# A change to a kernel

A Trainium2 kernel in Tile. Each change is traced through the code before it is run; then its result is given, and at the end why.

## The inputs

From the reference program:

~~~python
D_MODEL = 1024
BATCH = 1
SEQ = 512
DEPTH = 2
DEC_BATCH = 8
DEC_SEQ = 8
PAST_LEN = 1024
PAGE_SIZE = 128
N_MIXERS = 2
N_LRU = (DEPTH + 1) // 2
N_ATT = DEPTH // 2
D_RNN = (3 * D_MODEL) // 2
N_BLOCKS = 16
BLOCK_W = D_RNN // N_BLOCKS
CONV_W = 4
LRU_C = 8.0
N_HEADS = 16
HEAD_DIM = D_MODEL // N_HEADS
D_ATT = N_HEADS * HEAD_DIM
WINDOWS = (128, 512, 2048)
DILATIONS = (1, 4, 16)
N_GROUPS = 3
QKV_W = 3 * N_GROUPS * D_ATT
ATT_SCALE = HEAD_DIM ** -0.5
NEG_INF = -1e30
EPS = 1e-6
kernel_name = "hybrid_rglru_dilated_swa_adaln_step"
_drawn_inputs = setup_inputs
def setup_inputs(seed: int = 0) -> dict:
    key = jax.random.key(seed)
    ks = jax.random.split(key, 32)
    nrm = lambda k, shape, s: jax.random.normal(k, shape, jnp.float32) * s
    buf_lens = [min(w, PAST_LEN) for w in WINDOWS]
    lam = jax.random.uniform(ks[20], (N_LRU, D_RNN), jnp.float32, 0.9, 0.999)
    return {
        "x_prompt": nrm(ks[0], (BATCH, SEQ, D_MODEL), 1.0),
        "x_sample": nrm(ks[1], (DEC_BATCH, DEC_SEQ, D_MODEL), 1.0),
        "state_conv": nrm(ks[2], (N_LRU, DEC_BATCH, CONV_W - 1, D_RNN), 0.5),
        "state_h": nrm(ks[3], (N_LRU, DEC_BATCH, D_RNN), 0.5),
        "cache_kv_g0": nrm(ks[4], (N_ATT, DEC_BATCH, buf_lens[0], 2, N_HEADS, HEAD_DIM), 1.0),
        "cache_kv_g1": nrm(ks[5], (N_ATT, DEC_BATCH, buf_lens[1], 2, N_HEADS, HEAD_DIM), 1.0),
        "cache_kv_g2": nrm(ks[6], (N_ATT, DEC_BATCH, buf_lens[2], 2, N_HEADS, HEAD_DIM), 1.0),
        "c_prompt": nrm(ks[7], (BATCH, D_MODEL), 1.0),
        "c_sample": nrm(ks[8], (DEC_BATCH, D_MODEL), 1.0),
        "norm_g": 1.0 + nrm(ks[9], (DEPTH, D_MODEL), 0.02),
        "ada_w": nrm(ks[10], (DEPTH, D_MODEL, 3 * D_MODEL), 0.3 * D_MODEL ** -0.5),
        "ada_b": nrm(ks[11], (DEPTH, 3 * D_MODEL), 0.02),
        "final_g": 1.0 + nrm(ks[12], (D_MODEL,), 0.02),
        "lru_w_in": nrm(ks[13], (N_LRU, D_MODEL, 2 * D_RNN), D_MODEL ** -0.5),
        "lru_conv_w": nrm(ks[14], (N_LRU, CONV_W, D_RNN), CONV_W ** -0.5),
        "lru_conv_b": nrm(ks[15], (N_LRU, D_RNN), 0.02),
        "lru_wa": nrm(ks[16], (N_LRU, N_BLOCKS, BLOCK_W, BLOCK_W), BLOCK_W ** -0.5),
        "lru_ba": nrm(ks[17], (N_LRU, D_RNN), 0.02),
        "lru_wx": nrm(ks[18], (N_LRU, N_BLOCKS, BLOCK_W, BLOCK_W), BLOCK_W ** -0.5),
        "lru_bx": nrm(ks[19], (N_LRU, D_RNN), 0.02),
        "lru_lambda": jnp.log(lam) - jnp.log1p(-lam),
        "lru_w_out": nrm(ks[21], (N_LRU, D_RNN, D_MODEL), D_RNN ** -0.5),
        "att_w_in": nrm(ks[22], (N_ATT, D_MODEL, QKV_W + D_ATT), D_MODEL ** -0.5),
        "att_w_out": nrm(ks[23], (N_ATT, D_ATT, D_MODEL), D_ATT ** -0.5),
    }
def setup_inputs(seed=0):
    import zlib
    import numpy as np
    out = dict(_drawn_inputs(seed))
    spreads = {}
    factors = {'cache_kv_g0': 3.777,
     'cache_kv_g1': 8.0,
     'cache_kv_g2': 8.0,
     'norm_g': 2.765,
     'final_g': 2.881,
     'lru_ba': 8.0,
     'lru_bx': 8.0}
    for name, (base, spread) in spreads.items():
        noise = np.random.default_rng([zlib.crc32(name.encode()), seed]).standard_normal(out[name].shape)
        drawn = base * np.exp(spread * noise) if base else spread * noise
        out[name] = __import__('jax').numpy.asarray(drawn.astype(out[name].dtype))
    for name, factor in factors.items():
        out[name] = (out[name] * factor).astype(out[name].dtype)
    return out
~~~

## The kernel

This version passes the check below. Parts that the changes do not touch are left out, as marked.

~~~python
from contextlib import ExitStack
import numpy as np
import concourse.bass as bass
import concourse.tile as tile
from concourse import mybir
from concourse._compat import with_exitstack
F32 = mybir.dt.float32
F32R = mybir.dt.float32r
AF = mybir.ActivationFunctionType
ALU = mybir.AluOpType
AX = mybir.AxisListType
PSUM = bass.MemoryType.PSUM
DRAM = bass.MemoryType.DRAM
DM = 1024
NT = 576
NP = 512
CHUNKS = ((0, 256), (256, 576))
DR = 1536
# ... lines 19 to 24 left out
S_OFF = {"g0": 0, "new": 128, "g1": 224, "g2": 736}
S_W = 1248
def shape_consts():
    neg = np.float32(-1e30)
    p = np.arange(128)
    eye = np.eye(128, dtype=np.float32)
# ... lines 31 to 34 left out
    small = np.concatenate([eye, sel], axis=1)
    r, s = p // 32, p % 32
    tabp = np.zeros((128, 1536), np.float32)
    for B in range(4):
        tq = (128 * B + 4 * s + r)[:, None]
        k0 = []
        for b in ([B - 1, B] if B else [B]):
            k0.append(128 * b + p)
        tk0 = np.concatenate(k0)[None, :]
# ... lines 44 to 54 left out
    same, tn = (c32 // 8) == b4, c32 % 8
# ... lines 56 to 65 left out
    return np.ascontiguousarray(small), np.ascontiguousarray(tab)
@with_exitstack
def kernel_body(
    ctx: ExitStack,
    tc: tile.TileContext,
    x_prompt, x_sample, state_conv, state_h, cache0, cache1, cache2,
    c_prompt, c_sample, norm_g, ada_w, ada_b, final_g,
    lru_w_in, lru_conv_w, lru_conv_b, lru_wa, lru_ba, lru_wx, lru_bx, lru_lambda, lru_w_out,
    att_w_in, att_w_out, c_small, c_tab,
    y_prompt, y_sample, p_conv, p_h, p_kv0, p_kv1, p_kv2, s_conv, s_h, s_kv0, s_kv1, s_kv2,
):
    nc = tc.nc
    V, S, G, T = nc.vector, nc.scalar, nc.gpsimd, nc.tensor
    base = ctx.enter_context(tc.tile_pool(name="base", bufs=1))
    wp = ctx.enter_context(tc.tile_pool(name="wp", bufs=2))
    ps = ctx.enter_context(tc.tile_pool(name="ps", bufs=1, space=PSUM))
    dram = ctx.enter_context(tc.tile_pool(name="dram", bufs=1, space=DRAM))
    def bank(tag, bufs, name):
        return ps.tile([128, 512], F32, name=name, tag=tag, bufs=bufs)
    mm_bank = lambda: bank("mm", 3, "mm")
    tp_bank = lambda: bank("tp", 2, "tp")
# ... lines 87 to 157 stand in the diff
        t = pool.tile([128, n], F32, name="nt")
        V.tensor_scalar(v, ms, 1.0 / DM, EPS, ALU.mult, ALU.add)
        S.activation(y, v, AF.Sqrt)
        V.reciprocal(y, y)
        V.tensor_tensor(t, y, y, ALU.mult)
# ... lines 163 to 255 stand in the diff
    l2 = lp.tile([128, 12], F32, name="l2")
    V.tensor_scalar(la, lamT, -1.0, None, ALU.mult)
    V.tensor_tensor(lz, la, lamT, ALU.max)
    S.activation(lz, lz, AF.Exp, scale=-1.0)
    V.tensor_scalar(lw, lz, 2.0, None, ALU.add)
    V.reciprocal(lw, lw)
    V.tensor_tensor(lw, lw, lz, ALU.mult)
    V.tensor_tensor(l2, lw, lw, ALU.mult)
    V.tensor_scalar(lz, l2, 1.0 / 19.0, None, ALU.mult)
    for n in (17, 15, 13, 11, 9, 7, 5, 3):
        V.scalar_tensor_tensor(lz, lz, 1.0 / n, l2, ALU.add, ALU.mult)
# ... lines 267 to 402 stand in the diff
        V.scalar_tensor_tensor(dst[:, cs], pt[:, 0:256], modT[0][:, 16 + m, 0:1], x[:, cs], ALU.mult, ALU.add)
# ... lines 404 to 451 stand in the diff
    nc.scalar.dma_start(tab, c_tab)
    tabp, tabs, hmask = tab[:, 0:1536], tab[:, 1536:2784], tab[:, 2784:3040]
    ysel, slr = tab[:, 3040:3072], tab[:, 3072:3076]
    y = ap.tile([128, 8, NT], F32, name="y")
    QB = ap.tile([128, 3, 2, 8, 32], F32, name="QB")
    G.memset(QB, 0.0)
    PT12 = [ap.tile([128, 4, 2, 128], F32, name=f"PT12{i}") for i in range(2)]
    for t in PT12:
        G.memset(t, 0.0)
    caches = (cache0, cache1, cache2)
    p_kv = (p_kv0, p_kv1, p_kv2)
    s_kv = (s_kv0, s_kv1, s_kv2)
    flip = [0]
    def evac(dst, src):
        flip[0] ^= 1
        if flip[0]:
            S.activation(dst, src, AF.Copy)
        else:
            V.tensor_copy(dst, src)
# ... lines 471 to 483 stand in the diff
        hp = 2 * hq + hpi
        q, k, tok = [], [], []
# ... lines 486 to 492 stand in the diff
                    if c == 0:
                        S.activation(dst[:, cs], pt[:, 0:256], AF.Copy, scale=0.125)
                    else:
                        order = "p (b s r) -> p b r s" if g == 0 else "p (r b s) -> p b r s"
                        evac(dst.rearrange(order, b=4, r=4)[:, 2 * half:2 * half + 2],
                             pt[:, 0:256].rearrange("p (b r s) -> p b r s", b=2, r=4))
                    if half and c == 0:
                        for e in range(2):
                            hl = 2 * hpi + e
                            V.tensor_scalar(QB[64 * e:64 * e + 64, g, hpi, :, 8 * hl:8 * hl + 8],
# ... lines 503 to 509 stand in the diff
                if c == 1:
                    k.append(dst)
                hd = slice(128 * hp, 128 * hp + 128)
                if g == 0:
                    if c == 2:
                        tp = tp_bank()
                        for b in range(4):
                            T.transpose(tp[:, 128 * b:128 * b + 128], dst[:, 128 * b:128 * b + 128], eye)
                        t = t512("tok", 5)
                        evac(t, tp)
                        tok.append(t)
                        kn = t[:, 384:512]
                    else:
                        tp = tp_bank()
                        T.transpose(tp[:, 0:128], dst[:, 384:512], eye)
                        kn = ap.tile([128, 128], F32, name="kn", tag="kn", bufs=2)
                        evac(kn, tp[:, 0:128])
                    nc.gpsimd.dma_start(p_kv0[0, 0].rearrange("t c h d -> t c (h d)")[:, c - 1, hd], kn)
                else:
                    tp = tp_bank()
                    for r in range(4):
                        T.transpose(tp[:, 128 * r:128 * r + 128], dst[:, 128 * r:128 * r + 128], eye)
                    t = t512("tok", 5)
                    evac(t, tp)
# ... lines 534 to 536 left out
                    if c == 2:
                        tok.append(t)
        return q, k, tok
    def prompt_att(hp, q, k, tok):
        PT0 = [ap.tile([128, 896], F32, name="PT0", tag="PT0", bufs=2) for _ in range(2)]
        for B in range(4):
            w0, w1 = (256 if B else 128), 32 * (B + 1)
            W = w0 + 2 * w1
            for hh in range(2):
                rows_ = slice(64 * hh, 64 * hh + 64)
                sc = sc_bank()
                T.matmul(sc[:, 0:w0], q[0][rows_, 128 * B:128 * B + 128],
                         k[0][rows_, 128 * (B + 1) - w0:128 * (B + 1)], start=True, stop=True)
                for g in (1, 2):
                    for r in range(4):
                        T.matmul(sc[32 * r:32 * r + 32, w0 + (g - 1) * w1:w0 + g * w1],
                                 q[g][rows_, 128 * B + 32 * r:128 * B + 32 * r + 32],
                                 k[g][rows_, 128 * r:128 * r + w1], start=True, stop=True, skip_group_check=True)
                p = t512("p", 2)
                nm = ap.tile([128, 3], F32, name="nm", tag="nm", bufs=4)
                V.scalar_tensor_tensor(p[:, 0:W], tabp[:, WOFF[B]:WOFF[B] + W], SLOPES[2 * hp + hh], sc[:, 0:W],
                                       ALU.mult, ALU.add)
                V.tensor_reduce(nm[:, 0:1], p[:, 0:W], axis=AX.X, op=ALU.max, negate=True)
                S.activation(p[:, 0:W], p[:, 0:W], AF.Exp, bias=nm[:, 0:1], accum_out=nm[:, 1:2])
                V.reciprocal(nm[:, 2:3], nm[:, 1:2])
                V.tensor_scalar(p[:, 0:W], p[:, 0:W], nm[:, 2:3], None, ALU.mult)
                tp = tp_bank()
                for i in range(w0 // 128):
                    T.transpose(tp[:, 128 * i:128 * i + 128], p[:, 128 * i:128 * i + 128], eye)
                for g in (1, 2):
                    T.transpose(tp[0:w1, 128 + 128 * g:256 + 128 * g], p[:, w0 + (g - 1) * w1:w0 + g * w1], eye)
                c0 = 256 * B + 128 - w0 if B else 0
# ... lines 569 to 585 left out
    def kv_new(hq, KVN):
        KVt = ap.tile([96, 2, 2, 256], F32, name="KVt", tag="KVt", bufs=1)
        for kv in range(2):
            tp = tp_bank()
            for bg in range(2):
                for hpi in range(2):
                    c0 = 256 * bg + 128 * hpi
# ... lines 593 to 600 left out
    def load_cache(g, kv, hp, b):
# ... lines 602 to 607 left out
        else:
            src = cache2[0, b, :, kv].rearrange("(s c e) h d -> e s c (h d)", s=64, e=2)
# ... lines 610 to 612 left out
    def sample_att(hq, bg, KVN, KVt):
# ... lines 614 to 655 left out
        S.activation(Sb, Sb, AF.Exp, bias=nm[:, 0:1], accum_out=nm[:, 1:2])
        V.reciprocal(nm[:, 2:3], nm[:, 1:2])
        pT = ap.tile([128, 10, 128], F32, name="pT", tag="pT", bufs=1)
        tp = tp_bank()
        T.transpose(tp[:, 0:128], Sb[:, 0:128], eye)
        T.transpose(tp[0:96, 128:256], Sb[:, 128:224], eye)
        evac(pT[:, 0], tp[:, 0:128])
        evac(pT[0:96, 1], tp[0:96, 128:256])
        for g in (1, 2):
            tp = tp_bank()
            for c in range(4):
                c0 = S_OFF[f"g{g}"] + 128 * c
                T.transpose(tp[:, 128 * c:128 * c + 128], Sb[:, c0:c0 + 128], eye)
            evac(pT[:, 4 * g - 2:4 * g + 2], tp.rearrange("p (c q) -> p c q", c=4))
        pv = pv_bank()
        T.matmul(pv[:, 0:256], pT[0:96, 1], KVt[:, 1, bg], start=True, stop=False, skip_group_check=True)
        for hpi in range(2):
            cs = slice(128 * hpi, 128 * hpi + 128)
            vr = load_cache(0, 1, 2 * hq + hpi, 4 * bg)
            for b in range(4):
                T.matmul(pv[32 * b:32 * b + 32, cs], pT[:, 0, 32 * b:32 * b + 32], vr[:, b],
                         start=False, stop=False, skip_group_check=True)
            for g in (1, 2):
                vr = [load_cache(g, 1, 2 * hq + hpi, 4 * bg + b) for b in range(4)]
                for c in range(4):
                    for b in range(4):
                        T.matmul(pv[32 * b:32 * b + 32, cs], pT[:, 4 * g - 2 + c, 32 * b:32 * b + 32], vr[b][:, c],
                                 start=False, stop=(g == 2 and c == 3 and hpi == 1), skip_group_check=True)
        ym = ap.tile([128, 256], F32, name="ym", tag="ym", bufs=2)
        V.scalar_tensor_tensor(ym, pv[:, 0:256], nm[:, 2:3], hmask, ALU.mult, ALU.mult)
        tp = tp_bank()
        for hpi in range(2):
            T.matmul(tp[:, 32 * hpi:32 * hpi + 32], ym[:, 128 * hpi:128 * hpi + 128], ysel, start=True, stop=True)
        ys = y[:, 2 * hq:2 * hq + 2, NP + 32 * bg:NP + 32 * bg + 32]
# ... lines 690 to 698 left out
    for m in range(8):
        split(y[:, m], hH[:, m], hL[:, m])
    att.close()
    fp = ctx.enter_context(tc.tile_pool(name="fin", bufs=1))
    fg = fp.tile([128, DM], F32, name="fg")
    nc.scalar.dma_start(fg, final_g.rearrange("(o d) -> o d", o=1).broadcast_to([128, DM]))
    yt = fp.tile([128, 5, DM], F32, name="ytok")
    for m in range(8):
        W = load_w(att_w_out[0, :, 128 * m:128 * (m + 1)], 8)
        xr = fp.tile([128, NT], F32, name="xr1", tag="xr1", bufs=2)
        nc.scalar.dma_start(xr, xs_dram[1][:, m])
        yf = fp.tile([128, NT], F32, name="yf", tag="yf", bufs=2)
        def fevac(half, pt):
            dst = yf[:, 256 * half:256 * half + 256].rearrange("p (b s r) -> p b r s", b=2, r=4)
            S.activation(dst, pt[:, 0:256].rearrange("p (b r s) -> p b r s", b=2, r=4), AF.Copy,
                         scale=modT[1][:, 16 + m, 0:1])
# ... lines 715 to 721 stand in the diff
            T.transpose(a[:, 128 * i:128 * i + 128], yf[:, 128 * i:128 * i + 128], eye)
        T.transpose(b[0:64, 0:128], yf[:, NP:], eye)
        evac(yt[:, 0:4, fs], a.rearrange("p (i f) -> p i f", i=4))
        evac(yt[0:64, 4, fs], b[0:64, 0:128])
    fs0 = fp.tile([128, 5], F32, name="fs0")
    fr = fp.tile([128, 5], F32, name="fr")
    V.memset(fs0, 1.0)
    for i in range(5):
        n = 128 if i < 4 else 64
        o = fp.tile([128, DM], F32, name="fo", tag="fo", bufs=3)
        S.activation(o[0:n], yt[0:n, i], AF.Square, accum_out=fs0[0:n, i:i + 1])
    rsqrt(fp, fs0, fr)
    for i in range(5):
        n = 128 if i < 4 else 64
        o = fp.tile([128, DM], F32, name="fo", tag="fo", bufs=3)
        V.scalar_tensor_tensor(o[0:n], yt[0:n, i], fr[0:n, i:i + 1], fg[0:n], ALU.mult, ALU.mult)
# ... lines 738 to 741 left out
_INS = ['x_prompt', 'x_sample', 'state_conv', 'state_h', 'cache_kv_g0', 'cache_kv_g1', 'cache_kv_g2',
        'c_prompt', 'c_sample', 'norm_g', 'ada_w', 'ada_b', 'final_g', 'lru_w_in', 'lru_conv_w', 'lru_conv_b',
        'lru_wa', 'lru_ba', 'lru_wx', 'lru_bx', 'lru_lambda', 'lru_w_out', 'att_w_in', 'att_w_out']
# ... lines 745 to 748 left out
def kernel(**inputs):
# ... lines 750 to 756 left out
    small, tab = shape_consts()
    for name, a in [(n, inputs[n]) for n in _INS] + [("c_small", small), ("c_tab", tab)]:
        a = _np.ascontiguousarray(a)
        arrays[f"in_{name}_dram"] = a
        args.append(nc.dram_tensor(f"in_{name}_dram", a.shape, _mybir.dt.from_np(a.dtype), kind="ExternalInput").ap())
    for i, shape in enumerate(_OUTS):
        args.append(nc.dram_tensor(f"out_{i}_dram", shape, _mybir.dt.float32, kind="ExternalOutput").ap())
# ... lines 764 to 767 left out
~~~

## The check

Each version is built for the chip and then run in the instruction-level simulator with its race detector on. The run must end, and the outputs must be finite and agree with the reference within bounds. A version can fail by a data race, a semaphore race, a deadlock, NaN or inf, wrong values, a read of memory that it has not written, or a refusal by the build. The simulator fills memory that was never written with NaN and refuses most reads of bytes that still belong to an earlier tile. Tile gives a tile its slot at its first write; tiles of one tag take their slots in the order in which the code first writes them, while other ready work may be reordered; a deadlock over slots is found when the kernel is built.

## Change 1, to the kernel above

~~~diff
--- before.py
+++ after.py
@@ -87,71 +87,112 @@
     sc_bank = lambda: bank("sc", 2, "sc")
     pv_bank = lambda: bank("pv", 1, "pv")
     small = base.tile([128, 138], F32, name="small")
-    nc.sync.dma_start(small, c_small)
     eye, sel = small[:, 0:128], small[:, 128:138]
     ones = base.tile([128, 128], F32, name="ones")
-    V.memset(ones, 1.0)
     hH = base.tile([128, 8, NT], F32R, name="hH")
     hL = base.tile([128, 8, NT], F32R, name="hL")
     modT = [base.tile([128, 24, 10], F32, name=f"mod{l}") for l in range(2)]
-    vecT = base.tile([128, 112], F32, name="vecT")
-    adabT = base.tile([128, 48], F32, name="adabT")
-    h0T = base.tile([128, 8, 12], F32, name="h0T")
-    cvT = base.tile([128, 24, 12], F32, name="cvT")
-    cT = base.tile([128, 8, 32], F32, name="cT")
     xs_dram = [dram.tile([128, 8, NT], F32, name=f"xres{l}") for l in range(2)]
+    lsm = ExitStack()
+    lsp = lsm.enter_context(tc.tile_pool(name="lsmall", bufs=1))
+    vecT = lsp.tile([128, 112], F32, name="vecT")
+    adabT = lsp.tile([128, 48], F32, name="adabT")
+    cT = lsp.tile([128, 8, 32], F32, name="cT")
+    h0T = lsp.tile([128, 8, 12], F32, name="h0T")
+    cvT = lsp.tile([128, 24, 12], F32, name="cvT")
     cw = vecT[:, 0:48].rearrange("p (k j) -> p k j", k=4)
     cb, ba, bx, lamT = (vecT[:, 48 + 12 * i:60 + 12 * i] for i in range(4))
     ng = vecT[:, 96:112].rearrange("p (l j) -> p l j", l=2)
+    def smp(ap):
+        return ap.rearrange("p (b t) -> p b t", t=8)
+    def per_batch(col):
+        return col.unsqueeze(2).broadcast_to([128, 8, 8])
     def split(x, H, L):
         S.activation(H, x, AF.Copy)
         V.tensor_tensor(L, x, H.bitcast(F32), ALU.subtract)
-    def load_w(src, kt):
+    def load_raw(src, kt):
         raw = wp.tile([128, 8, 128], F32, name="wraw", tag="wraw", bufs=3)[:, :kt]
         nc.sync.dma_start(raw, src.rearrange("(k p) c -> p k c", p=128))
+        return raw
+    def split_w(raw, kt):
         H = wp.tile([128, 8, 128], F32R, name="wH", tag="wH", bufs=2)[:, :kt]
         L = wp.tile([128, 8, 128], F32R, name="wL", tag="wL", bufs=2)[:, :kt]
         split(raw, H, L)
         return H, L
-    def project(parts, XH, XL, evac):
-        n = sum(k for _, _, k, _ in parts)
+    def load_w(src, kt):
+        return split_w(load_raw(src, kt), kt)
+    def project(parts, evac):
+        n = sum(len(p[2]) for p in parts)
         for half in range(2):
             c0, c1 = CHUNKS[half]
-            cs = slice(c0, c1)
             pt = mm_bank()[:, :c1 - c0]
             i = 0
-            for H, L, kt, k0 in parts:
-                for k in range(kt):
+            for H, L, xs in parts:
+                for k, (XH, XL) in enumerate(xs):
                     for a, b in ((H, XH), (H, XL), (L, XH)):
-                        T.matmul(pt, a[:, k], b[:, k0 + k, cs], start=(i == 0), stop=(i == 3 * n - 1))
+                        T.matmul(pt, a[:, k], b[:, c0:c1], start=(i == 0), stop=(i == 3 * n - 1))
                         i += 1
             evac(half, pt)
-    def load_rows(pool, src, n, name):
-        t = pool.tile([128, 128], F32, name=name)
-        nc.scalar.dma_start(t[0:n], src)
-        return t
-    def ada_part(pool, l, ch):
-        pt = sc_bank()
-        for q in range(4):
-            w = wp.tile([128, 8, 128], F32, name="adaw", tag="wraw", bufs=3).rearrange("p (k a) c -> p k (a c)", k=2)
-            nc.sync.dma_start(
-                w, ada_w[l, 256 * q:256 * (q + 1), 512 * ch:512 * (ch + 1)].rearrange("(k p) c -> p k c", p=128))
-            for k in range(2):
-                kt = 2 * q + k
-                j = kt % 4
-                T.matmul(pt[32 * j:32 * j + 32], cT[:, kt], w[:, k], start=(q < 2), stop=(q >= 2))
+    def project_wide(ws, xs, evacs):
+        pts = []
+        for o in range(3):
+            a = mm_bank()
+            b = sc_bank() if o < 2 else pv_bank()
+            pts.append((a[:, 0:256], b[:, 0:320]))
+        n = len(xs)
+        for k, (XH, XL) in enumerate(xs):
+            for o, (H, L) in enumerate(ws):
+                for half in range(2):
+                    c0, c1 = CHUNKS[half]
+                    for i, (a, b) in enumerate(((H, XH), (H, XL), (L, XH))):
+                        T.matmul(pts[o][half], a[:, k], b[:, c0:c1], start=(k == 0 and i == 0),
+                                 stop=(k == n - 1 and i == 2))
+        for o in range(3):
+            for half in range(2):
+                evacs[o](half, pts[o][half])
+    hX = [(hH[:, k], hL[:, k]) for k in range(8)]
+    def ada_mod(pool, l, pt, f0, f1):
         part = pool.tile([128, 512], F32, name="adap", tag="adap", bufs=1)
         V.tensor_copy(part, pt)
         mt = tp_bank()[:, 0:40].rearrange("p (f c) -> p f c", c=10)
         for f in range(4):
             T.matmul(mt[:, f], part[:, 128 * f:128 * (f + 1)], sel, start=True, stop=True)
-        fs = slice(4 * ch, 4 * ch + 4)
-        bias = adabT[:, 24 * l + 4 * ch:24 * l + 4 * ch + 4]
-        V.tensor_tensor(modT[l][:, fs], mt, bias.unsqueeze(2).broadcast_to([128, 4, 10]), ALU.add)
-        if ch in (2, 3):
-            g = ng[:, l, 4 * (ch - 2):4 * (ch - 2) + 4]
-            V.scalar_tensor_tensor(modT[l][:, fs], modT[l][:, fs], 1.0,
-                                   g.unsqueeze(2).broadcast_to([128, 4, 10]), ALU.add, ALU.mult)
+        for i, f in ((0, f0), (2, f1)):
+            bias = adabT[:, 24 * l + f:24 * l + f + 2].unsqueeze(2).broadcast_to([128, 2, 10])
+            V.tensor_tensor(modT[l][:, f:f + 2], mt[:, i:i + 2], bias, ALU.add)
+            if 8 <= f < 16:
+                g = ng[:, l, f - 8:f - 6].unsqueeze(2).broadcast_to([128, 2, 10])
+                V.scalar_tensor_tensor(modT[l][:, f:f + 2], modT[l][:, f:f + 2], 1.0, g, ALU.add, ALU.mult)
+    def ada_cols(l, f0, f1, k0, k1):
+        w = ada_w[l, 128 * k0:128 * k1].rearrange("(k p) c -> p k c", p=128)
+        if f1 == f0 + 2:
+            return [(slice(0, 4), w[:, :, 128 * f0:128 * f0 + 512])]
+        return [(slice(0, 2), w[:, :, 128 * f0:128 * f0 + 256]), (slice(2, 4), w[:, :, 128 * f1:128 * f1 + 256])]
+    def ada_part(pool, l, f0, f1, wpool=None, kstep=2):
+        pt = sc_bank()
+        ws = []
+        for k0 in range(0, 8, kstep):
+            if wpool is None:
+                w = wp.tile([128, 8, 128], F32, name="adaw", tag="wraw", bufs=3).rearrange(
+                    "p (k a) c -> p k a c", k=2)
+            else:
+                w = wpool.tile([128, kstep, 4, 128], F32, name="adaw", tag="adaw", bufs=4)
+            for fs, src in ada_cols(l, f0, f1, k0, k0 + kstep):
+                nc.sync.dma_start(w[:, :, fs].rearrange("p k a c -> p k (a c)"), src)
+            ws.append(w)
+            if f1 == f0 + 2:
+                for k in range(kstep):
+                    j = (k0 + k) % 4
+                    T.matmul(pt[32 * j:32 * j + 32], cT[:, k0 + k], w[:, k].rearrange("p a c -> p (a c)"),
+                             start=(k0 + k < 4), stop=(k0 + k >= 4))
+        if f1 != f0 + 2:
+            for a in range(2):
+                for kt in range(8):
+                    j = kt % 4
+                    T.matmul(pt[32 * j:32 * j + 32, 256 * a:256 * a + 256], cT[:, kt],
+                             ws[kt // kstep][:, kt % kstep, 2 * a:2 * a + 2].rearrange("p a c -> p (a c)"),
+                             start=(kt < 4), stop=(kt >= 4), skip_group_check=True)
+        ada_mod(pool, l, pt, f0, f1)
     def rsqrt(pool, ms, y):
         n = ms.shape[-1]
         v = pool.tile([128, n], F32, name="nv")
@@ -163,93 +204,108 @@
         V.tensor_tensor(t, t, v, ALU.mult)
         V.tensor_scalar(t, t, -0.5, 1.5, ALU.mult, ALU.add)
         V.tensor_tensor(y, y, t, ALU.mult)
-    def modulate(pool, l, kt, xn):
-        h = pool.tile([128, NT], F32, name="hmod", tag="hmod", bufs=2)
+    def token_bcast(pool, rs):
+        bcp, bcs = tp_bank(), tp_bank()
+        for i in range(5):
+            n = 128 if i < 4 else 64
+            dg = pool.tile([128, 128], F32, name="dg", tag="dg", bufs=2)
+            V.tensor_scalar(dg[0:n, 0:n], eye[0:n, 0:n], rs[0:n, i:i + 1], None, ALU.mult)
+            dst = bcp[:, 128 * i:128 * (i + 1)] if i < 4 else bcs[:, 0:64]
+            T.matmul(dst, ones[0:n], dg[0:n, 0:n], start=True, stop=True)
+        return bcp, bcs[:, 0:64]
+    def modulate(h, l, kt, xn):
         A, Bv = modT[l][:, 8 + kt], modT[l][:, kt]
         V.tensor_scalar(h[:, 0:NP], xn[:, 0:NP], A[:, 0:1], Bv[:, 0:1], ALU.mult, ALU.add)
-        hs = h[:, NP:].rearrange("p (b t) -> p b t", t=8)
-        V.tensor_tensor(hs, xn[:, NP:].rearrange("p (b t) -> p b t", t=8),
-                        A[:, 1:9].unsqueeze(2).broadcast_to([128, 8, 8]), ALU.mult)
-        V.tensor_tensor(hs, hs, Bv[:, 1:9].unsqueeze(2).broadcast_to([128, 8, 8]), ALU.add)
+        hs = smp(h[:, NP:])
+        V.tensor_tensor(hs, smp(xn[:, NP:]), per_batch(A[:, 1:9]), ALU.mult)
+        V.tensor_tensor(hs, hs, per_batch(Bv[:, 1:9]), ALU.add)
         split(h, hH[:, kt], hL[:, kt])
     start = ExitStack()
     sp = start.enter_context(tc.tile_pool(name="start", bufs=1))
     c_sb = sp.tile([16, DM], F32, name="c_sb")
-    nc.scalar.dma_start(c_sb[0:1], c_prompt)
-    nc.scalar.dma_start(c_sb[1:9], c_sample)
+    nc.sync.dma_start(c_sb[0:1], c_prompt)
+    nc.sync.dma_start(c_sb[1:9], c_sample)
+    nc.sync.dma_start(small, c_small)
+    xin = sp.tile([128, 5, DM], F32, name="xin")
+    for i in range(4):
+        nc.scalar.dma_start(xin[:, i], x_prompt[0, 128 * i:128 * (i + 1)])
+    nc.scalar.dma_start(xin[0:64, 4], x_sample.rearrange("b t d -> (b t) d"))
+    V.memset(ones, 1.0)
+    V.memset(cT, 0.0)
     csg = sp.tile([16, DM], F32, name="csg")
     S.activation(csg[0:9], c_sb[0:9], AF.Sigmoid)
     V.tensor_tensor(csg[0:9], csg[0:9], c_sb[0:9], ALU.mult)
-    V.memset(cT, 0.0)
     ct = tp_bank()
     for k in range(8):
         T.transpose(ct[:, 16 * k:16 * k + 9], csg[0:9, 128 * k:128 * (k + 1)], eye[0:9, 0:9])
     V.tensor_copy(cT[:, :, 0:9], ct[:, 0:128].rearrange("p (k c) -> p k c", c=16)[:, :, 0:9])
     rows = sp.tile([128, 128], F32, name="rows")
-    nc.scalar.dma_start(rows[0:48], lru_conv_w[0].rearrange("k (j p) -> (k j) p", p=128))
+    nc.gpsimd.dma_start(rows[0:48], lru_conv_w[0].rearrange("k (j p) -> (k j) p", p=128))
     for i, v in enumerate((lru_conv_b, lru_ba, lru_bx, lru_lambda)):
-        nc.scalar.dma_start(rows[48 + 12 * i:60 + 12 * i], v[0].rearrange("(j p) -> j p", p=128))
-    nc.scalar.dma_start(rows[96:112], norm_g.rearrange("l (j p) -> (l j) p", p=128))
-    abr = load_rows(sp, ada_b.rearrange("l (j p) -> (l j) p", p=128), 48, "abr")
+        nc.gpsimd.dma_start(rows[48 + 12 * i:60 + 12 * i], v[0].rearrange("(j p) -> j p", p=128))
+    nc.gpsimd.dma_start(rows[96:112], norm_g.rearrange("l (j p) -> (l j) p", p=128))
+    abr = sp.tile([48, 128], F32, name="abr")
+    nc.gpsimd.dma_start(abr, ada_b.rearrange("l (j p) -> (l j) p", p=128))
+    hrow = [sp.tile([96, 128], F32, name=f"hrow{i}") for i in range(4)]
+    srows = state_conv[0].rearrange("b k (j p) -> (b k j) p", p=128)
+    nc.gpsimd.dma_start(hrow[0], state_h[0].rearrange("b (j p) -> (b j) p", p=128))
+    for i in range(3):
+        nc.gpsimd.dma_start(hrow[1 + i], srows[96 * i:96 * (i + 1)])
     vt = tp_bank()
     T.transpose(vt[:, 0:112], rows[0:112], eye[0:112, 0:112])
-    T.transpose(vt[:, 128:176], abr[0:48], eye[0:48, 0:48])
+    T.transpose(vt[:, 128:176], abr, eye[0:48, 0:48])
     V.tensor_copy(vecT, vt[:, 0:112])
     V.tensor_copy(adabT, vt[:, 128:176])
-    hrow = load_rows(sp, state_h[0].rearrange("b (j p) -> (b j) p", p=128), 96, "hrow")
-    srows = state_conv[0].rearrange("b k (j p) -> (b k j) p", p=128)
-    crow = [load_rows(sp, srows[96 * i:96 * (i + 1)], 96, f"crow{i}") for i in range(3)]
-    st = tp_bank()
-    for i, rw in enumerate([hrow] + crow):
-        T.transpose(st[:, 96 * i:96 * (i + 1)], rw[0:96], eye[0:96, 0:96])
-    V.tensor_copy(h0T, st[:, 0:96].rearrange("p (b j) -> p b j", j=12))
-    V.tensor_copy(cvT, st[:, 96:384].rearrange("p (b j) -> p b j", j=12))
-    xin = sp.tile([128, 5, DM], F32, name="xin")
-    nc.scalar.dma_start(xin[:, 0:4], x_prompt[0].rearrange("(i p) d -> p i d", p=128))
-    nc.scalar.dma_start(xin[0:64, 4], x_sample.rearrange("b t d -> (b t) d"))
-    xn = sp.tile([128, 5, DM], F32, name="xn")
+    xT = sp.tile([128, 8, NT], F32, name="xT")
+    xsq = sp.tile([128, DM], F32, name="xsq")
     ssum = sp.tile([128, 5], F32, name="ssum")
     rstd = sp.tile([128, 5], F32, name="rstd")
     V.memset(ssum, 1.0)
     for i in range(5):
         n = 128 if i < 4 else 64
-        S.activation(xn[0:n, i], xin[0:n, i], AF.Square, accum_out=ssum[0:n, i:i + 1])
-    rsqrt(sp, ssum, rstd)
+        S.activation(xsq[0:n], xin[0:n, i], AF.Square, accum_out=ssum[0:n, i:i + 1])
     for i in range(5):
         n = 128 if i < 4 else 64
-        V.tensor_scalar(xn[0:n, i], xin[0:n, i], rstd[0:n, i:i + 1], None, ALU.mult)
-    xnT = sp.tile([128, 8, NT], F32, name="xnT")
+        for kq in range(2):
+            a = mm_bank()
+            for k in range(4):
+                kt = 4 * kq + k
+                T.transpose(a[:, 128 * k:128 * k + n], xin[0:n, i, 128 * kt:128 * (kt + 1)], eye[0:n, 0:n])
+            dst = xT[:, 4 * kq:4 * kq + 4, 128 * i:128 * i + n]
+            src = a.rearrange("p (k c) -> p k c", k=4)[:, :, 0:n]
+            if kq:
+                S.activation(dst, src, AF.Copy)
+            else:
+                V.tensor_copy(dst, src)
+    rsqrt(sp, ssum, rstd)
+    nc.scalar.dma_start(xs_dram[0], xT)
+    bcp, bcs = token_bcast(sp, rstd)
+    xn = sp.tile([128, 8, NT], F32, name="xn")
     for kt in range(8):
-        fs = slice(128 * kt, 128 * (kt + 1))
-        xt = sp.tile([128, NT], F32, name="xt", tag="xt", bufs=2)
-        for src, dst, e in ((xn, xnT[:, kt], 0), (xin, xt, 1)):
-            a, b = tp_bank(), pv_bank()
-            for i in range(4):
-                T.transpose(a[:, 128 * i:128 * (i + 1)], src[:, i, fs], eye)
-            T.transpose(b[:, 0:64], src[0:64, 4, fs], eye[0:64, 0:64])
-            if e:
-                S.activation(dst[:, 0:NP], a, AF.Copy)
-            else:
-                V.tensor_copy(dst[:, 0:NP], a)
-            V.tensor_copy(dst[:, NP:], b[:, 0:64])
-        nc.scalar.dma_start(xs_dram[0][:, kt], xt)
-    for ch in range(4):
-        ada_part(sp, 0, ch)
-    for kt in range(8):
-        modulate(sp, 0, kt, xnT[:, kt])
+        V.tensor_tensor(xn[:, kt, 0:NP], xT[:, kt, 0:NP], bcp, ALU.mult)
+        V.tensor_tensor(xn[:, kt, NP:], xT[:, kt, NP:], bcs, ALU.mult)
+    raw0 = []
+    for c in range(4):
+        ada_part(sp, 0, 2 * c, 8 + 2 * c, sp, 4)
+        if c == 0:
+            raw0 = [load_raw(lru_w_in[0, :, 128 * j:128 * (j + 1)], 8) for j in range(3)]
+        for kt in (2 * c, 2 * c + 1):
+            h = sp.tile([128, NT], F32, name="hmod", tag="hmod", bufs=2)
+            modulate(h, 0, kt, xn[:, kt])
+    st = tp_bank()
+    for i, rw in enumerate(hrow):
+        T.transpose(st[:, 96 * i:96 * (i + 1)], rw, eye[0:96, 0:96])
+    V.tensor_copy(h0T, st[:, 0:96].rearrange("p (b j) -> p b j", j=12))
+    V.tensor_copy(cvT, st[:, 96:384].rearrange("p (b j) -> p b j", j=12))
     start.close()
     lru = ExitStack()
     lp = lru.enter_context(tc.tile_pool(name="lru", bufs=1))
-    yH = lp.tile([128, 12, NT], F32R, name="yH")
-    yL = lp.tile([128, 12, NT], F32R, name="yL")
+    def grp(tag, bufs, dt=F32):
+        return lp.tile([128, 3, NT], dt, name=tag, tag=tag, bufs=bufs)
     stT = lp.tile([128, 12, 36], F32, name="stT")
-    lwork = ExitStack()
-    lp = lwork.enter_context(tc.tile_pool(name="lwork", bufs=1))
-    nsp = lp.tile([128, 12], F32, name="nsp")
     csp = lp.tile([128, 12], F32, name="csp")
-    graw = [lp.tile([128, 896], F32, name=f"graw{i}") for i in range(2)]
-    for g in graw:
-        G.memset(g, 0.0)
+    graw = lp.tile([128, 896], F32, name="graw")
+    G.memset(graw, 0.0)
     la = lp.tile([128, 12], F32, name="la")
     lz = lp.tile([128, 12], F32, name="lz")
     lw = lp.tile([128, 12], F32, name="lw")
@@ -267,136 +323,134 @@
     V.scalar_tensor_tensor(lz, lz, 1.0, lw, ALU.add, ALU.mult)
     V.tensor_scalar(la, la, 0.0, None, ALU.max)
     V.scalar_tensor_tensor(la, lz, 2.0, la, ALU.mult, ALU.add)
-    V.tensor_scalar(nsp, la, -8.0, None, ALU.mult)
     V.tensor_scalar(csp, la, 8.0, None, ALU.mult)
-    def smp(ap):
-        return ap.rearrange("p (b t) -> p b t", t=8)
-    def lt(name, bufs, dt=F32):
-        return lp.tile([128, NT], dt, name=name, tag=name, bufs=bufs)
-    def xb_tile(j):
-        H, L = load_w(lru_w_in[0, :, 128 * j:128 * (j + 1)], 8)
-        xp = lp.tile([128, 603], F32, name="xpad", tag="xpad", bufs=2)
-        xps = xp[:, 515:603].rearrange("p (b t) -> p b t", t=11)
-        V.memset(xp[:, 0:3], 0.0)
-        V.tensor_copy(xps[:, :, 0:3], cvT[:, :, j].rearrange("p (b k) -> p b k", k=3))
-        def evac(half, pt):
-            if half == 0:
-                S.activation(xp[:, 3:259], pt, AF.Copy)
-            else:
-                S.activation(xp[:, 259:515], pt[:, 0:256], AF.Copy)
-                V.tensor_copy(xps[:, :, 3:], smp(pt[:, 256:]))
-        project([(H, L, 8, 0)], hH, hL, evac)
-        G.tensor_copy(stT[:, j, 0:3], xp[:, 512:515])
-        G.tensor_copy(stT[:, j, 4:28].rearrange("p (b k) -> p b k", k=3), xps[:, :, 8:11])
-        xc = lt("xc", 3)
-        for k in range(4):
-            for dst, src in ((xc[:, 0:NP], xp[:, k:k + NP]), (smp(xc[:, NP:]), xps[:, :, k:k + 8])):
-                if k == 0:
-                    V.tensor_scalar(dst, src, cw[:, 0, j:j + 1], cb[:, j:j + 1], ALU.mult, ALU.add)
+    def xb_group(g, raws=None):
+        xp = [lp.tile([128, 603], F32, name="xpad", tag="xpad", bufs=3) for _ in range(3)]
+        xps = [t[:, 515:603].rearrange("p (b t) -> p b t", t=11) for t in xp]
+        def make(o):
+            def evac(half, pt):
+                if half == 0:
+                    S.activation(xp[o][:, 3:259], pt, AF.Copy)
                 else:
-                    V.scalar_tensor_tensor(dst, src, cw[:, k, j:j + 1], dst, ALU.mult, ALU.add)
-        xH, xL = lt("xcH", 3, F32R), lt("xcL", 3, F32R)
-        split(xc, xH, xL)
+                    S.activation(xp[o][:, 259:515], pt[:, 0:256], AF.Copy)
+                    V.tensor_copy(xps[o][:, :, 3:], smp(pt[:, 256:]))
+            return evac
+        xc = grp("XC", 2)
+        xH, xL = grp("XH", 1, F32R), grp("XL", 1, F32R)
+        def conv(o):
+            j = 3 * g + o
+            G.tensor_copy(stT[:, j, 0:3], xp[o][:, 512:515])
+            G.tensor_copy(stT[:, j, 4:28].rearrange("p (b k) -> p b k", k=3), xps[o][:, :, 8:11])
+            for k in range(4):
+                for dst, src in ((xc[:, o, 0:NP], xp[o][:, k:k + NP]), (smp(xc[:, o, NP:]), xps[o][:, :, k:k + 8])):
+                    if k == 0:
+                        V.tensor_scalar(dst, src, cw[:, 0, j:j + 1], cb[:, j:j + 1], ALU.mult, ALU.add)
+                    else:
+                        V.scalar_tensor_tensor(dst, src, cw[:, k, j:j + 1], dst, ALU.mult, ALU.add)
+            split(xc[:, o], xH[:, o], xL[:, o])
+        for o in range(3):
+            V.memset(xp[o][:, 0:3], 0.0)
+            V.tensor_copy(xps[o][:, :, 0:3], cvT[:, :, 3 * g + o].rearrange("p (b k) -> p b k", k=3))
+        if raws:
+            project_wide([split_w(r, 8) for r in raws], hX, [make(o) for o in range(3)])
+            for o in range(3):
+                conv(o)
+        else:
+            for o in range(3):
+                j = 3 * g + o
+                project([load_w(lru_w_in[0, :, 128 * j:128 * (j + 1)], 8) + (hX,)], make(o))
+                conv(o)
         return xc, xH, xL
     PIECES = {(0, 0): 0, (0, 1): 1, (1, 0): 2, (1, 1): 3, (1, 2): 4, (2, 1): 5, (2, 2): 6}
     RUNS = ((0, 0, 96, 0, 0), (1, 0, 32, 96, 96), (1, 32, 96, 0, 352), (2, 0, 64, 64, 448),
             (2, 64, 96, 0, 704), (3, 0, 96, 32, 800))
-    def gate_w(i, w, g):
+    def gate_w(w, g):
         for blk, r0, r1, p0, col in RUNS:
-            nc.sync.dma_start(graw[i][p0:p0 + r1 - r0, col:col + 96], w[0, 4 * g + blk, r0:r1])
+            nc.sync.dma_start(graw[p0:p0 + r1 - r0, col:col + 96], w[0, 4 * g + blk, r0:r1])
         H = lp.tile([128, 7, 128], F32R, name="gH", tag="gH", bufs=2)
         L = lp.tile([128, 7, 128], F32R, name="gL", tag="gL", bufs=2)
-        split(graw[i].rearrange("p (k c) -> p k c", c=128), H, L)
+        split(graw.rearrange("p (k c) -> p k c", c=128), H, L)
         return H, L
     def gates(g, xs):
-        ws = [gate_w(0, lru_wa, g), gate_w(1, lru_wx, g)]
-        ut, at, mt = [], [], []
+        xc, xH, xL = xs
+        R, IG, A, M = grp("R", 1), grp("IG", 1), grp("A", 1), grp("M", 2)
+        ws = [gate_w(lru_wa, g), gate_w(lru_wx, g)]
         for o in range(3):
             j = 3 * g + o
             ins = [a for a in range(3) if (a, o) in PIECES]
-            res = [lt("rg", 3), lt("ig", 3)]
-            for (H, L), dst, bias in zip(ws, res, (ba, bx)):
+            for (H, L), dst, bias in zip(ws, (R, IG), (ba, bx)):
                 for half in range(2):
                     c0, c1 = CHUNKS[half]
-                    cs = slice(c0, c1)
                     pt = sc_bank()[:, :c1 - c0]
                     n = 0
                     for a in ins:
                         pc = PIECES[(a, o)]
-                        for w, x in ((H, xs[a][1]), (H, xs[a][2]), (L, xs[a][1])):
-                            T.matmul(pt, w[:, pc], x[:, cs], start=(n == 0), stop=(n == 3 * len(ins) - 1))
+                        for w, x in ((H, xH), (H, xL), (L, xH)):
+                            T.matmul(pt, w[:, pc], x[:, a, c0:c1], start=(n == 0), stop=(n == 3 * len(ins) - 1))
                             n += 1
-                    S.activation(dst[:, cs], pt, AF.Sigmoid, bias=bias[:, j:j + 1])
-            r, ig = res
-            G.tensor_tensor(ig, ig, xs[o][0], ALU.mult)
-            ut.append((r, ig))
+                    S.activation(dst[:, o, c0:c1], pt, AF.Sigmoid, bias=bias[:, j:j + 1])
+            V.tensor_scalar(R[:, o], R[:, o], csp[:, j:j + 1], None, ALU.mult)
+            G.tensor_tensor(IG[:, o], IG[:, o], xc[:, o], ALU.mult)
+        S.activation(A, R, AF.Exp, scale=-1.0)
+        S.activation(R, R, AF.Tanh)
+        G.tensor_tensor(M, A, A, ALU.mult)
+        V.scalar_tensor_tensor(R, M, 1.0, R, ALU.add, ALU.mult)
+        S.activation(R, R, AF.Sqrt)
+        V.tensor_tensor(IG, R, IG, ALU.mult)
+        first = lambda t: t[:, :, NP:].rearrange("p o (b t) -> p o b t", t=8)[:, :, :, 0]
+        tmp = lp.tile([128, 3, 8], F32, name="htmp", tag="htmp", bufs=1)
+        V.tensor_tensor(tmp, first(A), h0T[:, :, 3 * g:3 * g + 3].rearrange("p b o -> p o b"), ALU.mult)
+        V.tensor_tensor(first(IG), first(IG), tmp, ALU.add)
+        V.memset(first(A), 0.0)
         for o in range(3):
             j = 3 * g + o
-            r, ig = ut[o]
-            a = lt("at", 3)
-            S.activation(a, r, AF.Exp, scale=nsp[:, j:j + 1])
-            S.activation(r, r, AF.Tanh, scale=csp[:, j:j + 1])
-            m = lt("mt", 1)
-            G.tensor_tensor(m, a, a, ALU.mult)
-            V.scalar_tensor_tensor(r, m, 1.0, r, ALU.add, ALU.mult)
-            at.append(a)
-        hs = []
-        for o in range(3):
-            S.activation(ut[o][0], ut[o][0], AF.Sqrt)
+            V.tensor_tensor_scan(M[:, o], A[:, o], IG[:, o], 0.0, ALU.mult, ALU.add)
+            G.tensor_copy(stT[:, j, 3:4], M[:, o, NP - 1:NP])
+            G.tensor_copy(stT[:, j, 28:36], smp(M[:, o, NP:])[:, :, 7])
+        return M
+    def gb_group(g, hs):
+        last = g == 3
+        YH = grp("XH", 1, F32R) if last else grp("YH", 3, F32R)
+        YL = grp("XL", 1, F32R) if last else grp("YL", 3, F32R)
         for o in range(3):
             j = 3 * g + o
-            r, ig = ut[o]
-            a = at[o]
-            V.tensor_tensor(ig, r, ig, ALU.mult)
-            first = lambda t: smp(t[:, NP:])[:, :, 0]
-            tmp = lp.tile([128, 8], F32, name="htmp", tag="htmp", bufs=2)
-            V.tensor_tensor(tmp, first(a), h0T[:, :, j], ALU.mult)
-            V.tensor_tensor(first(ig), first(ig), tmp, ALU.add)
-            V.memset(first(a), 0.0)
-            h = lt("hs", 3)
-            V.tensor_tensor_scan(h, a, ig, 0.0, ALU.mult, ALU.add)
-            G.tensor_copy(stT[:, j, 3:4], h[:, NP - 1:NP])
-            G.tensor_copy(stT[:, j, 28:36], smp(h[:, NP:])[:, :, 7])
-            hs.append(h)
-        return hs
-    def gb_tile(j, h):
-        H, L = load_w(lru_w_in[0, :, DR + 128 * j:DR + 128 * (j + 1)], 8)
-        yt = lt("yt", 1)
-        def evac(half, pt):
-            cs = slice(*CHUNKS[half])
-            sg = lp.tile([128, 320], F32, name="sg", tag="sg", bufs=1)[:, :cs.stop - cs.start]
-            S.activation(sg, pt, AF.Sigmoid)
-            V.tensor_tensor(yt[:, cs], pt, sg, ALU.mult)
-            G.tensor_tensor(yt[:, cs], yt[:, cs], h[:, cs], ALU.mult)
-        project([(H, L, 8, 0)], hH, hL, evac)
-        split(yt, yH[:, j], yL[:, j])
-    xs = [xb_tile(o) for o in range(3)]
-    for ch in (4, 5):
-        ada_part(lp, 0, ch)
-    for g in range(4):
-        hs = gates(g, xs)
-        if g < 3:
-            xs = [xb_tile(3 * g + 3 + o) for o in range(3)]
-        for o in range(3):
-            gb_tile(3 * g + o, hs[o])
-        if g < 3:
-            for ch in (2 * g, 2 * g + 1):
-                ada_part(lp, 1, ch)
-    lwork.close()
-    nrm = ExitStack()
-    x1p = nrm.enter_context(tc.tile_pool(name="x1", bufs=1))
-    so = [tp_bank(), tp_bank(), sc_bank()]
-    sto = x1p.tile([64, DR], F32, name="sto")
-    for i in range(3):
-        for o in range(4):
-            T.transpose(so[i][0:36, 128 * o:128 * (o + 1)], stT[:, 4 * i + o], eye)
-        V.tensor_copy(sto[0:36, 512 * i:512 * (i + 1)], so[i][0:36])
-    nc.scalar.dma_start(p_conv[0, 0], sto[0:3])
-    nc.scalar.dma_start(p_h[0], sto[3:4])
-    nc.scalar.dma_start(s_conv[0].rearrange("b k d -> (b k) d"), sto[4:28])
-    nc.scalar.dma_start(s_h[0], sto[28:36])
+            yt = lp.tile([128, NT], F32, name="yt", tag="yt", bufs=1)
+            def evac(half, pt):
+                cs = slice(*CHUNKS[half])
+                sg = lp.tile([128, 320], F32, name="sg", tag="sg", bufs=1)[:, :cs.stop - cs.start]
+                S.activation(sg, pt, AF.Sigmoid)
+                V.tensor_tensor(yt[:, cs], pt, sg, ALU.mult)
+                G.tensor_tensor(yt[:, cs], yt[:, cs], hs[:, o, cs], ALU.mult)
+            project([load_w(lru_w_in[0, :, DR + 128 * j:DR + 128 * (j + 1)], 8) + (hX,)], evac)
+            split(yt, YH[:, o], YL[:, o])
+        return [(YH[:, o], YL[:, o]) for o in range(3)]
+    adas = [(0, 16, 18), (0, 20, 22)] + [(1, 2 * c, 8 + 2 * c) for c in range(4)] + [(1, 16, 18), (1, 20, 22)]
+    def next_ada(n=1):
+        for _ in range(n):
+            if adas:
+                ada_part(lp, *adas.pop(0))
+    yX = []
+    x0 = xb_group(0, raw0)
+    x1g = xb_group(1)
+    m0 = gates(0, x0)
+    next_ada()
+    x2 = xb_group(2)
+    m1 = gates(1, x1g)
+    next_ada()
+    yX += gb_group(0, m0)
+    next_ada()
+    x3 = xb_group(3)
+    m2 = gates(2, x2)
+    next_ada()
+    yX += gb_group(1, m1)
+    next_ada()
+    m3 = gates(3, x3)
+    next_ada()
+    yX += gb_group(2, m2)
+    next_ada(2)
+    yX += gb_group(3, m3)
     def gate_sample(l, m, dst, pt):
-        V.tensor_tensor(smp(dst), smp(pt), modT[l][:, 16 + m, 1:9].unsqueeze(2).broadcast_to([128, 8, 8]), ALU.mult)
+        V.tensor_tensor(smp(dst), smp(pt), per_batch(modT[l][:, 16 + m, 1:9]), ALU.mult)
     def residual0(m, half, pt, x, dst):
         c0 = CHUNKS[half][0]
         cs = slice(c0, c0 + 256)
@@ -404,48 +458,61 @@
         if half:
             gate_sample(0, m, dst[:, NP:], pt[:, 256:])
             V.tensor_tensor(dst[:, NP:], dst[:, NP:], x[:, NP:], ALU.add)
-    x1 = x1p.tile([128, 8, NT], F32, name="x1")
-    acc = x1p.tile([128, NT], F32, name="acc")
+    xg = [grp("XC", 2), grp("XC", 2), grp("R", 1)]
+    x1 = [xg[m // 3][:, m % 3] for m in range(8)]
+    sqs = grp("IG", 1)
+    acc = sqs[:, 2]
+    xr = None
     for m in range(8):
         parts = []
         for q in range(2):
-            H, L = load_w(lru_w_out[0, 768 * q:768 * (q + 1), 128 * m:128 * (m + 1)], 6)
-            parts.append((H, L, 6, 6 * q))
-        xr = x1p.tile([128, NT], F32, name="xr", tag="xr", bufs=2)
-        nc.scalar.dma_start(xr, xs_dram[0][:, m])
-        project(parts, yH, yL, lambda half, pt: residual0(m, half, pt, xr, x1[:, m]))
-        nc.scalar.dma_start(xs_dram[1][:, m], x1[:, m])
+            w = load_w(lru_w_out[0, 768 * q:768 * (q + 1), 128 * m:128 * (m + 1)], 6)
+            parts.append(w + (yX[6 * q:6 * q + 6],))
+        if m % 3 == 0:
+            xr = grp("M", 2)
+            n = min(3, 8 - m)
+            nc.scalar.dma_start(xr[:, 0:n], xs_dram[0][:, m:m + n])
+        project(parts, lambda half, pt: residual0(m, half, pt, xr[:, m % 3], x1[m]))
+        nc.scalar.dma_start(xs_dram[1][:, m], x1[m])
         if m == 0:
-            S.activation(acc, x1[:, m], AF.Square)
+            S.activation(acc, x1[m], AF.Square)
         else:
-            sq = x1p.tile([128, NT], F32, name="sq", tag="sq", bufs=2)
-            S.activation(sq, x1[:, m], AF.Square)
-            G.tensor_tensor(acc, acc, sq, ALU.add)
-    rst = x1p.tile([128, 5], F32, name="rst")
+            sq = sqs[:, m % 2]
+            S.activation(sq, x1[m], AF.Square)
+            if m < 7:
+                G.tensor_tensor(acc, acc, sq, ALU.add)
+    sto = grp("A", 1).rearrange("p a b -> p (a b)")
+    for i in range(3):
+        so = tp_bank()
+        for o in range(4):
+            T.transpose(so[0:36, 128 * o:128 * (o + 1)], stT[:, 4 * i + o], eye)
+        S.activation(sto[0:36, 512 * i:512 * (i + 1)], so[0:36], AF.Copy)
+    nc.gpsimd.dma_start(p_conv[0, 0], sto[0:3, 0:DR])
+    nc.gpsimd.dma_start(p_h[0], sto[3:4, 0:DR])
+    nc.gpsimd.dma_start(s_conv[0].rearrange("b k d -> (b k) d"), sto[4:28, 0:DR])
+    nc.gpsimd.dma_start(s_h[0], sto[28:36, 0:DR])
+    rst0 = lp.tile([128, 5], F32, name="rst0")
+    rst = lp.tile([128, 5], F32, name="rst")
+    V.memset(rst0, 1.0)
     sm = tp_bank()
-    rst0 = x1p.tile([128, 5], F32, name="rst0")
-    V.memset(rst0, 1.0)
     for i in range(5):
         n = 128 if i < 4 else 64
-        T.matmul(sm[0:n, 2 * i:2 * i + 2], acc[:, 128 * i:128 * i + n], ones[:, 0:2], start=True, stop=True)
-        V.tensor_copy(rst0[0:n, i:i + 1], sm[0:n, 2 * i:2 * i + 1])
-    rsqrt(x1p, rst0, rst)
-    bcp, bcs = tp_bank(), sc_bank()
-    for i in range(5):
-        n = 128 if i < 4 else 64
-        dg = x1p.tile([128, 128], F32, name="dg", tag="dg", bufs=2)
-        V.tensor_scalar(dg[0:n, 0:n], eye[0:n, 0:n], rst[0:n, i:i + 1], None, ALU.mult)
-        dst = bcp[:, 128 * i:128 * (i + 1)] if i < 4 else bcs[:, 0:64]
-        T.matmul(dst, ones[0:n], dg[0:n, 0:n], start=True, stop=True)
+        for q, t in enumerate((acc, sqs[:, 1])):
+            T.matmul(sm[0:n, 2 * i:2 * i + 2], t[:, 128 * i:128 * i + n], ones[:, 0:2], start=(q == 0), stop=(q == 1))
+    V.tensor_copy(rst0[:, 0:4], sm[:, 0:8].rearrange("p (i c) -> p i c", c=2)[:, :, 0])
+    V.tensor_copy(rst0[0:64, 4:5], sm[0:64, 8:9])
+    rsqrt(lp, rst0, rst)
+    bcp, bcs = token_bcast(lp, rst)
+    nat = lambda ap: ap.rearrange("p (b s r) -> p b r s", b=4, r=4)
     for kt in range(8):
-        xn1 = x1p.tile([128, NT], F32, name="xn1", tag="xn1", bufs=2)
-        nat = lambda ap: ap.rearrange("p (b s r) -> p b r s", b=4, r=4)
-        V.tensor_tensor(xn1[:, 0:NP].rearrange("p (b r s) -> p b r s", b=4, r=4), nat(x1[:, kt, 0:NP]), nat(bcp),
+        tm = grp("M", 2)
+        xn1, h = tm[:, 0], tm[:, 1]
+        V.tensor_tensor(xn1[:, 0:NP].rearrange("p (b r s) -> p b r s", b=4, r=4), nat(x1[kt][:, 0:NP]), nat(bcp),
                         ALU.mult)
-        V.tensor_tensor(xn1[:, NP:], x1[:, kt, NP:], bcs[:, 0:64], ALU.mult)
-        modulate(x1p, 1, kt, xn1)
-    nrm.close()
+        V.tensor_tensor(xn1[:, NP:], x1[kt][:, NP:], bcs, ALU.mult)
+        modulate(h, 1, kt, xn1)
     lru.close()
+    lsm.close()
     att = ExitStack()
     ap = att.enter_context(tc.tile_pool(name="att", bufs=1))
     tab = ap.tile([128, 3076], F32, name="tab")
@@ -471,13 +538,13 @@
     def t512(name, bufs):
         return ap.tile([128, 512], F32, name=name, tag=name, bufs=bufs)
     for m in range(8):
-        H, L = load_w(att_w_in[0, :, 9216 + 128 * m:9216 + 128 * (m + 1)], 8)
+        W = load_w(att_w_in[0, :, 9216 + 128 * m:9216 + 128 * (m + 1)], 8)
         def gate_evac(half, pt):
             cs = slice(*CHUNKS[half])
             sg = ap.tile([128, 320], F32, name="asg", tag="asg", bufs=1)[:, :cs.stop - cs.start]
             S.activation(sg, pt, AF.Sigmoid)
             V.tensor_tensor(y[:, m, cs], pt, sg, ALU.mult)
-        project([(H, L, 8, 0)], hH, hL, gate_evac)
+        project([W + (hX,)], gate_evac)
     def res_view(ap_):
         return ap_.rearrange("p (b r s) -> p b r s", b=4, r=4)
     def qkv(hq, hpi, KVN):
@@ -486,7 +553,7 @@
         for g in range(3):
             for c in range(3):
                 col = 3072 * g + 1024 * c + 128 * hp
-                H, L = load_w(att_w_in[0, :, col:col + 128], 8)
+                W = load_w(att_w_in[0, :, col:col + 128], 8)
                 dst = t512("vT", 2) if c == 2 else t512("qk", 9)
                 def pevac(half, pt):
                     cs = slice(256 * half, 256 * half + 256)
@@ -503,7 +570,7 @@
                                             smp(pt[64 * e:64 * e + 64, 256:]), 0.125, None, ALU.mult)
                     elif half:
                         V.tensor_copy(KVN[:, c - 1, hpi, :, g], pt[:, 256:].rearrange("p (a b) -> p a b", a=2))
-                project([(H, L, 8, 0)], hH, hL, pevac)
+                project([W + (hX,)], pevac)
                 if c == 0:
                     q.append(dst)
                     continue
@@ -715,7 +782,7 @@
             if half:
                 gate_sample(1, m, yf[:, NP:], pt[:, 256:])
                 V.tensor_tensor(yf, yf, xr, ALU.add)
-        project([W + (8, 0)], hH, hL, fevac)
+        project([W + (hX,)], fevac)
         fs = slice(128 * m, 128 * m + 128)
         a, b = tp_bank(), sc_bank()
         for i in range(4):
~~~

### Trace

1. Hunks in order.
 - Setup: `small` load and `ones` memset move later; `vecT`, `adabT`, `cT`, `h0T`, `cvT` move to pool `lsmall`.
 - Weight helpers: `load_w` splits into `load_raw` and `split_w` (tags `wraw` 3, `wH` 2, `wL` 2); `project` takes lists; `project_wide` is new, with six PSUM banks.
 - Ada: `ada_part` takes `f0, f1, wpool, kstep`, with a new two-run form; `ada_mod`, `ada_cols` are new.
 - Start phase: `xT`, `xn`, `token_bcast`, interleaved ada and modulate, `raw0`.
 - LRU phase: grouped tiles `XC XH XL R IG A M YH YL`, one `graw`, a new order of groups with `next_ada`.
 - Residual and norm: x1 lives in reused group tags; `sto` reuses `A`.
 - Attention and final: `project([W + (hX,)], ...)`.

2. Moved names. `eye` is first read by the `ct` transposes, after `nc.sync.dma_start(small, c_small)` in the text. `ones` is first read in `token_bcast`, after `V.memset(ones, 1.0)`. `cT` is cleared by `V.memset(cT, 0.0)` before its copy of columns 0:9, so columns 9:32 hold zeros. `h0T` and `cvT` are written before `start.close()`, and their readers, in `gates` and `xb_group`, come later. These close.

3. Start-phase ada: `ada_part(sp, 0, 2 * c, 8 + 2 * c, sp, 4)`. With kstep 4 the loop makes two tiles, and `adaw` has 4 slots. Since 8+2c is never 2c+2, the matmuls wait for both tiles; two of four slots suffice. Each `adaw` is 4*4*128*4 = 8192 B. `pt[32j.., 256a:256a+256]` runs a=0 for kt 0..7, then a=1. In each quadrant j the a=0 group has ended (kt = j, j+4) before the a=1 `start` clears the bank's bits there. So the order a=0 then a=1 is what keeps the two groups right, in line with the zero-region rule of the Trainium skill's PSUM page.

4. `ada_mod` takes `mt[:, 0:2]` for f0 and `mt[:, 2:4]` for f1. `ada_cols` puts columns 128*f0 in slots 0:2 and 128*f1 in slots 2:4. They match. The scale and gain branch covers 8 <= f < 16 with `ng` index f-8..f-6: correct.

5. `raw0` is loaded at c == 0 and takes all three `wraw` slots until `split_w`. Does anything need `wraw` in between? The start ada uses `adaw`, so no.

6. `project_wide([split_w(r, 8) for r in raws], ...)` needs three `wH` from two slots. The third `wH` waits for the release of the first, hence for the o=0 matmuls through k=7. In the code, k=0 o=2 stands before k=1 o=0. Does anything hold o=0 back? The six outputs are separate tiles in separate banks (mm 3, sc 2, pv 1), so the o=0 matmuls depend only on `ws[0]`, `hX` and their own banks. As ready work they may run ahead of o=2. They free slot 0, the third split follows, and o=2 runs. Survivable, though only by reordering.

7. LRU-phase space, in bytes.
 - base: 552+512+18432+18432+1920 = 39848. lsmall: 448+192+1024+384+1152 = 3200. wp: 7*4096 = 28672.
 - lp: a group is 3*576*4 = 6912. XC 2, XH 1, XL 1, R 1, IG 1, A 1, M 2, YH 3, YL 3 make 15, or 103680. stT 1728, five 48 B vectors 240, graw 3584, xpad 7236, gH and gL 14336, htmp 96, yt 2304, sg 1280, adap 2048, four 20 B vectors 80, dg 1024: 137636 in all.
 - Total 209356, against about 208 KiB = 212992. Some 3.6 KB remain; rounding small tiles up costs a few hundred bytes. It fits.

8. `next_ada`, first two entries: (0, 16, 18) and (0, 20, 22). Here f1 == f0+2, so kstep 2 gives four `wraw` tiles from three slots, but each tile's matmuls stand right after its load. The k0=0 tile is read by kt 0 and 1 only, then released, and the k0=6 tile takes its slot. Fine.

9. Third entry: (1, 0, 8), with `wpool=None, kstep=2`. Now f1 = 8 and f0+2 = 2, so the inner matmuls are skipped and the loop collects ws[0..3] first. `wraw` has `bufs=3`:
 - k0=0, 2, 4: ws[0], ws[1], ws[2] take the slots, once earlier weights are released.
 - k0=6: the DMA into ws[3] is its first write and needs ws[0] released.

 Who reads ws[0]? `ws[kt // kstep]` with kt 0 and 1, both for a=0 and for a=1. So its release waits for a=1 kt=0 and kt=1.

10. Can a=1 kt=0 run before ws[3] is loaded? The PE program for this `pt` is a=0 kt 0..7, then a=1 kt 0..7. a=0 kt=6 and kt=7 read ws[3]. Unlike step 6, all sixteen matmuls write one tile in one PSUM bank. Dependencies in PSUM are tracked by bank, and two TensorE writes to one bank within a tensor keep queue order. So a=1 kt=0 stands behind a=0 kt=7.
 The cycle is: ws[3]'s load waits for ws[0]'s release; that release waits for a=1 kt=0; that waits for a=0 kt=6 and 7; those wait for ws[3]'s load. `wraw` has no fourth slot, and later `load_w` tiles queue behind ws[3]. No other instruction can free ws[0].

11. Were the bank order not kept, could it slip through? After a=0 kt 0..5, quadrants 0 and 1 are complete, and a=1 kt 0 and 1 could free ws[0]. But a=1 kt=2 and 3, also ready, would use `start` in quadrants 2 and 3 and clear the a=0 bits there; a=0 kt=6 and 7 would then overwrite rather than add. That route risks wrong values. It is the weaker reading, as the bank rule fixes the order.

12. Remaining places, briefly. `graw` is zeroed once and both gate weights write the same RUNS, so its zeros stay. `acc` is `sqs[:, 2]`; m=1..6 alternate slots 1 and 0, and m=7 leaves its square in slot 1, added by the second `sm` matmul with `start=(q == 0)`. `sto` needs 1536 of 1728 columns. YH and YL hold groups 0..2 and the last group uses XH and XL: twelve entries in `yX`. `token_bcast` takes both `tp` banks after `sm` has been copied out. Nothing fails here.

13. Weighing. The cycle over `wraw` in the third `next_ada` holds on every schedule that keeps bank order, and it is a slot deadlock found when the kernel is built. Step 6 is a lesser risk of the same kind; step 11 is the fallback, wrong values. The forecast is a deadlock.

Verdict before the run: it deadlocks (chance of passing: 5 in 100).

### Result

The version deadlocked.

~~~text
DeadlockException: Deadlock detected!
Tile adaw_1719 (needed by I-1720, InstDMACopy from kernel.py::181) is waiting for a slot of tag 'wraw' of pool 'wp' (bufs=3); all of that tag's slots are held by adaw_1710, adaw_1713, adaw_1716.
If the tiles on a line above must be live at the same time, raise bufs= for their tag or give some of them another tag.
  line 831, in kernel: with _tile.TileContext(nc) as tc:
~~~

## Trying a fix

Steps 9 and 10 found it: adaw_1719 is ws[3] of the third next_ada, entry (1, 0, 8), and adaw_1710, adaw_1713 and adaw_1716 are ws[0] to ws[2], holding all three wraw slots of pool wp. Each tile's four blocks already lie in output order, so one 512-column matmul per kt suffices.

~~~diff
--- before.py
+++ after.py
@@ -171,5 +171,4 @@
     def ada_part(pool, l, f0, f1, wpool=None, kstep=2):
         pt = sc_bank()
-        ws = []
         for k0 in range(0, 8, kstep):
             if wpool is None:
@@ -180,17 +179,8 @@
             for fs, src in ada_cols(l, f0, f1, k0, k0 + kstep):
                 nc.sync.dma_start(w[:, :, fs].rearrange("p k a c -> p k (a c)"), src)
-            ws.append(w)
-            if f1 == f0 + 2:
-                for k in range(kstep):
-                    j = (k0 + k) % 4
-                    T.matmul(pt[32 * j:32 * j + 32], cT[:, k0 + k], w[:, k].rearrange("p a c -> p (a c)"),
-                             start=(k0 + k < 4), stop=(k0 + k >= 4))
-        if f1 != f0 + 2:
-            for a in range(2):
-                for kt in range(8):
-                    j = kt % 4
-                    T.matmul(pt[32 * j:32 * j + 32, 256 * a:256 * a + 256], cT[:, kt],
-                             ws[kt // kstep][:, kt % kstep, 2 * a:2 * a + 2].rearrange("p a c -> p (a c)"),
-                             start=(kt < 4), stop=(kt >= 4), skip_group_check=True)
+            for k in range(kstep):
+                j = (k0 + k) % 4
+                T.matmul(pt[32 * j:32 * j + 32], cT[:, k0 + k], w[:, k].rearrange("p a c -> p (a c)"),
+                         start=(k0 + k < 4), stop=(k0 + k >= 4))
         ada_mod(pool, l, pt, f0, f1)
     def rsqrt(pool, ms, y):
~~~

Every weight tile is now released after its own kstep matmuls, so ws[0] no longer waits for ws[3] and three wraw slots suffice. Each quadrant gets one start (kt = j) and one later add (kt = j + 4) over all 512 columns, so no second start clears bits. No tile is added, so the space total stays. The later reuse of XH, M and the tp banks looks acyclic, but the build had not yet scheduled past this point; a hidden fault there is the main risk. Chance of passing: 83 in 100.

The patched version passed the check.

The run confirms that one 512-column matmul per kt, issued right after each load, removes the wait and gives values that agree with the reference; the patched version was not run on a chip. The patch cures the fault for the check. It gives up the two 256-column passes but keeps the two-run column loads. A fourth `wraw` slot would take 4096 bytes, where step 7 leaves some 3.6 KB.

## Why change 1 failed

The rule comes from the code and the message: a slot of a tag is freed only after every access to its tile, so where the last reader of each earlier tile must wait for a reader of the last tile collected, all these tiles must fit in that tag's `bufs`. Gathering tiles in a list does not by itself require this: the three `wH` of step 6 pass through two slots, because the readers of the first need nothing from the third.

Before the change, `ada_part` issued the two matmuls of a tile right after its load, and no later pass read the tile again. Each slot could thus be freed without waiting for a fourth tile of the call.

On a chip. The build stops while the instructions are being ordered, so no program exists and nothing reaches a chip.

The trace in hindsight. Steps 9 and 10 decided it. Step 10 leaned on the queue order of TensorE writes to one bank, which the result supports.

The SBUF sum of step 7 recounts to 209356 of about 212,800 bytes.

Step 6's doubt about three `wH` in two slots is settled for the check: the repair leaves `project_wide` alone and the patched version builds and passes. Step 11's wrong-value route is gone there too, since no second `a` pass exists; in the failing version it was not run. Steps 9 and 10 rest on no left-out line.

To carry over. When a change gathers loaded tiles in a list and runs their consumers in two passes after the loop, compare the tiles gathered per call, for each pool and step it is called with, with that tag's `bufs`; if every early tile is still read in the second pass, and that pass must stay behind a first-pass read of the last tile, as it does here by the order of writes to one bank, all of them must be live at once.
